# A change to a kernel

A Trainium2 kernel in Tile. Each change is traced through the code before it is run; then its result is given, and at the end why.

## The inputs

From the reference program:

~~~python
D_MODEL = 1024
BATCH = 1
SEQ = 512
DEPTH = 2
N_BRANCH = 3
BRANCH_WIDTH = 512
HG_HEADS = 8
HG_DK = 128
HG_DV = BRANCH_WIDTH // HG_HEADS
HG_FDIM = HG_HEADS * HG_DK
HG_CHUNK = 64
HG_MIN_FORGET = 1e-6
DIL_GROUPS = ((128, 1), (512, 4), (2048, 16))
DIL_HEADS = 8
DIL_HEAD_DIM = BRANCH_WIDTH // DIL_HEADS
ALIBI_MAX_BIAS = 8.0
MASK_VALUE = -1e30
MLA_HEADS = 4
MLA_NOPE = 128
MLA_ROPE = 64
MLA_V = BRANCH_WIDTH // MLA_HEADS
MLA_Q_RANK = 384
MLA_KV_RANK = 256
MLA_Q_BLOCK = 128
ROPE_THETA = 10000.0
LN_EPS = 1e-5
RMS_EPS = 1e-6
DEEPNORM_ALPHA = (2 * DEPTH) ** 0.25
DEEPNORM_BETA = (8 * DEPTH) ** -0.25
N_IN = sum(n for _, n in IN_SPLITS)
kernel_name = 'hybrid_hgrn2_dilated_mla_encoder'
F32 = jnp.float32
_drawn_inputs = setup_inputs
def setup_inputs(seed: int = 0) -> dict:
    key = jax.random.key(seed)
    ks = jax.random.split(key, 16)
    n = jax.random.normal
    L = DEPTH
    return {
        'x': n(ks[0], (BATCH, SEQ, D_MODEL), F32),
        'positions': jnp.broadcast_to(jnp.arange(SEQ, dtype=jnp.int32)[None, :], (BATCH, SEQ)),
        'w_in': n(ks[1], (L, D_MODEL, N_IN), F32) * D_MODEL ** -0.5,
        'b_in': n(ks[2], (L, N_IN), F32) * 0.02,
        'hg_lb_fwd': n(ks[3], (L, HG_FDIM), F32) * 0.5,
        'hg_lb_bwd': n(ks[4], (L, HG_FDIM), F32) * 0.5,
        'hg_norm': 1.0 + 0.01 * n(ks[5], (L, BRANCH_WIDTH), F32),
        'mla_q_norm': 1.0 + 0.01 * n(ks[6], (L, MLA_Q_RANK), F32),
        'mla_kv_norm': 1.0 + 0.01 * n(ks[7], (L, MLA_KV_RANK), F32),
        'w_uq': n(ks[8], (L, MLA_Q_RANK, MLA_HEADS * (MLA_NOPE + MLA_ROPE)), F32) * MLA_Q_RANK ** -0.5,
        'w_ukv': n(ks[9], (L, MLA_KV_RANK, MLA_HEADS * (MLA_NOPE + MLA_V)), F32) * MLA_KV_RANK ** -0.5,
        'w_branch': n(ks[10], (L, N_BRANCH, BRANCH_WIDTH, D_MODEL), F32) * (DEEPNORM_BETA * BRANCH_WIDTH ** -0.5),
        'w_out': n(ks[11], (L, D_MODEL, D_MODEL), F32) * (DEEPNORM_BETA * D_MODEL ** -0.5),
        'ln_g': 1.0 + 0.01 * n(ks[12], (L, D_MODEL), F32),
        'ln_b': 0.01 * n(ks[13], (L, D_MODEL), F32),
    }
def setup_inputs(seed=0):
    import zlib
    import numpy as np
    out = dict(_drawn_inputs(seed))
    spreads = {}
    factors = {'b_in': 8.0,
     'hg_lb_fwd': 8.0,
     'hg_lb_bwd': 8.0,
     'hg_norm': 8.0,
     'mla_q_norm': 8.0,
     'mla_kv_norm': 8.0,
     'w_uq': 8.0,
     'w_ukv': 7.394,
     'ln_g': 4.068,
     'ln_b': 3.873}
    for name, (base, spread) in spreads.items():
        noise = np.random.default_rng([zlib.crc32(name.encode()), seed]).standard_normal(out[name].shape)
        drawn = base * np.exp(spread * noise) if base else spread * noise
        out[name] = jnp.asarray(drawn.astype(out[name].dtype))
    for name, factor in factors.items():
        out[name] = (out[name] * factor).astype(out[name].dtype)
    return out
~~~

## The kernel

This version passes the check below. Parts that the changes do not touch are left out, as marked.

~~~python
from contextlib import ExitStack
import numpy as np
import concourse.bass as bass
import concourse.tile as tile
from concourse import mybir
from concourse._compat import with_exitstack
F32 = mybir.dt.float32
F32R = mybir.dt.float32r
I32 = mybir.dt.int32
U8 = mybir.dt.uint8
AF = mybir.ActivationFunctionType
ALU = mybir.AluOpType
AX = mybir.AxisListType
PSUM = bass.MemoryType.PSUM
DRAM = bass.MemoryType.DRAM
D = 1024
S = 512
DEPTH = 2
KT = D // 128
NT = S // 128
HG_HEADS = 8
DIL_HEADS = 8
MLA_HEADS = 4
ALPHA = float((2 * DEPTH) ** 0.25)
QK_SCALE = float((128 + 64) ** -0.5)
LN_EPS = 1e-5
RMS_EPS = 1e-6
MIN_FORGET = 1e-6
MASKED = 1e30
KEY_SCALE = 2.0 ** -40
BUFS = {"a2": 16, "f2": 8, "acc": 8, "a4": 4, "f4": 6}
C_HQ, C_FF, C_FB, C_HI, C_HG = 0, 1024, 2048, 3072, 3584
C_DQ = (4096, 5632, 7168)
C_DK = (4608, 6144, 7680)
C_DV = (5120, 6656, 8192)
C_DG, C_CQ, C_CKV, C_KR, C_MG, C_MERGE = 8704, 9216, 9600, 9856, 9920, 10432
HG_LEVELS = (8, 16, 32, 64)
PI = float(np.pi)
def bias_col(c):
    return c // 128 if c <= C_KR else 78 + (c - C_MG) // 128
N_BIAS = 106
P_HGN, P_QN, P_KVN = 106, 110, 113
N_PAR = 115
def slopes():
    n = 3 * DIL_HEADS
    return np.asarray(2.0 ** (-8.0 * (np.arange(n) + 1) / n), dtype=np.float32)
def host_tables():
    i = np.arange(128)
    masks = np.zeros((128, len(HG_LEVELS), 128), np.int32)
    for n, m in enumerate(HG_LEVELS):
        a, b = i[:, None], i[None, :]
        masks[:, n, :] = (a // (2 * m) == b // (2 * m)) & (a // m != b // m)
    ident = np.eye(128, dtype=np.float32)
    big = np.float32(MASKED)
    c = np.arange(256)
    rel = np.abs(c[None, :] - 64 - i[:, None])
    mid = np.where(rel <= 64, rel.astype(np.float32), big)
    q3 = np.where(i < 64, 64 + i, i - 64)
    rel = np.abs(i[None, :] - q3[:, None])
    end = np.where(rel <= 64, rel.astype(np.float32), big)
    rel = np.abs(i[None, :] - i[:, None])
    g1 = np.where(rel <= 64, (4 * rel).astype(np.float32), big)
    ratio = 2.0 ** (-8.0 / 3.0)
    g2 = np.where(rel % 4 == 0, (4 * rel * ratio).astype(np.float32), big)
    sl = slopes()
    qs = np.zeros((128, 3, 4), np.float32)
    for g in range(3):
        for hp in range(4):
            for half in range(2):
                ref = sl[(min(g, 1)) * DIL_HEADS + 2 * hp + half]
                qs[64 * half:64 * half + 64, g, hp] = -(64.0 ** -0.5) / ref
    inv = np.float32(1.0) / (10000.0 ** (np.arange(32) / 32)).astype(np.float32)
    inv = np.tile(inv, 4)[:, None]
    consts = np.concatenate(
        [ident, mid, end, g1, g2, qs.reshape(128, 12), inv, np.ones((128, 1), np.float32)], axis=1
    ).astype(np.float32)
    return np.ascontiguousarray(consts), np.ascontiguousarray(masks.reshape(128, -1))
W_BLOCKS = {}
def _w_blocks():
# ... lines 80 to 99 left out
WARM = 2
ROT = ((0, 0, 64), (64, 32, 32), (96, 0, 32))
TM_BIAS = {C_HI: 0, C_DV[0]: 1, C_DV[1]: 2, C_DV[2]: 3}
# ... lines 103 to 105 left out
    blocks = np.empty((DEPTH, len(W_BLOCKS), 128, 1024), f)
# ... lines 107 to 141 left out
        for d, c, wd in ROT:
# ... lines 143 to 151 left out
    consts, masks = host_tables()
# ... lines 153 to 157 left out
N_CONST = 782
def fap(ap, off, dims):
    return bass.AP(ap.tensor, ap.offset + off, [list(ap.ap[0])] + [list(d) for d in dims])
def bcast(ap, dims):
    return bass.AP(ap.tensor, ap.offset, [list(ap.ap[0])] + [list(d) for d in dims])
@with_exitstack
def tile_encoder(ctx: ExitStack, tc: tile.TileContext, x, xt, positions, blocks, wuq, wuh, par_in, brow, lbp,
                 ln_g, ln_b, consts, masks, out):
    nc = tc.nc
    V, A = nc.vector, nc.scalar
    cst = ctx.enter_context(tc.tile_pool(name="cst", bufs=1))
    xp = ctx.enter_context(tc.tile_pool(name="xp", bufs=1))
    wraw = ctx.enter_context(tc.tile_pool(name="wraw", bufs=2))
    wsp = ctx.enter_context(tc.tile_pool(name="wsp", bufs=3))
    t2p = ctx.enter_context(tc.tile_pool(name="t2p", bufs=1))
    t4p = ctx.enter_context(tc.tile_pool(name="t4p", bufs=1))
    t8p = ctx.enter_context(tc.tile_pool(name="t8p", bufs=3))
    sm = ctx.enter_context(tc.tile_pool(name="sm", bufs=2))
    dram = ctx.enter_context(tc.tile_pool(name="dram", bufs=2, space=DRAM))
    ps_mm = ctx.enter_context(tc.tile_pool(name="ps_mm", bufs=4, space=PSUM))
    ps_at = ctx.enter_context(tc.tile_pool(name="ps_at", bufs=3, space=PSUM))
    ps_o = ctx.enter_context(tc.tile_pool(name="ps_o", bufs=1, space=PSUM))
    def t2(name, dt=F32, tag="a2"):
        return t2p.tile([128, 512], dt, tag=tag, bufs=BUFS[tag], name=name)
    def t4(name, dt=F32, tag="f4"):
        return t4p.tile([128, 2, 512], dt, tag=tag, bufs=BUFS[tag], name=name)
    def mm_bank(name):
        return ps_mm.tile([128, 512], F32, tag="mm", name=name)
    def at_bank(name):
        return ps_at.tile([128, 512], F32, tag="at", name=name)
    def o_bank(name):
        return ps_o.tile([128, 512], F32, tag="o", name=name)
    def after(first, *before):
        for b in before:
            tc.add_manual_dep(first.ins, b.ins.name, mybir.DependencyInfo(
                mybir.DependencyClass.Sync, mybir.DependencyReason.DATA), reason="together")
    con = cst.tile([128, N_CONST], F32, name="con")
    mask = cst.tile([128, len(HG_LEVELS) * 128], U8, name="mask")
    ident = con[:, O_ID:O_ID + 128]
    one_col = con[:, O_ONE:O_ONE + 1]
    def split(src, name, dst=None):
        if dst is None:
            dst = (t2(name + "h", F32R), t2(name + "l", F32R))
        hi, lo = dst
        A.copy(hi, src)
        V.tensor_tensor(lo, src, hi.bitcast(F32), ALU.subtract)
        return hi, lo
    def rsqrt(v, n, name):
        ti = sm.tile([128, n], I32, tag=f"rq_i{n}", name=name + "i")
        y = sm.tile([128, n], F32, tag=f"rq_y{n}", name=name + "y")
        t = sm.tile([128, n], F32, tag=f"rq_t{n}", name=name + "t")
        h = sm.tile([128, n], F32, tag=f"rq_h{n}", name=name + "h")
        V.tensor_scalar(ti, v.bitcast(I32), 1, None, ALU.logical_shift_right)
        V.tensor_scalar(y.bitcast(I32), ti, -1.0, 1597463007.0, ALU.mult, ALU.add)
        V.tensor_scalar(h, v, -0.5, None, ALU.mult)
        for _ in range(3):
# ... lines 214 to 217 left out
    def w_split(raw, name, eng=None):
        hi = wsp.tile(list(raw.shape), F32R, tag="whi", name=name + "h")
        lo = wsp.tile(list(raw.shape), F32R, tag="wlo", name=name + "l")
        A.copy(hi, raw)
        (eng or nc.gpsimd).tensor_tensor(lo, raw, hi.bitcast(F32), ALU.subtract)
        return hi, lo
    def w_load(src, shape, name):
        raw = wraw.tile([128] + list(shape), F32, tag="raw", name=name + "r")
        nc.sync.dma_start(fap(raw, 0, [[1, int(np.prod(shape))]]), src)
        return raw
    def w_chunk(l, key, shape, name):
        hgrn = key[0] == "tm" or key[0] == "fm" and key[1] < C_HG
        return w_split(w_load(blocks[l, W_BLOCKS[key]], shape, name), name, V if hgrn else None)
    def w_in_fm(l, c0):
        return w_chunk(l, ("fm", c0), (KT, 128), f"w{l}_{c0}")
    PASSES = ((0, 0), (0, 1), (1, 0))
    def mm3(ps, lhs, rhs, kt, late=False):
        steps = [(a, b, k) for a, b in PASSES for k in range(kt)]
        if late:
            steps.sort(key=lambda t: (t[2], t[1]))
        for n, (a, b, k) in enumerate(steps):
            nc.tensor.matmul(ps, lhs(a, k), rhs(b, k), start=n == 0, stop=n == 3 * kt - 1)
    def fm(xs, name, lhs, kt=KT, late=False):
        ps = mm_bank(name)
        mm3(ps, lhs, lambda b, k: xs[b][k], kt, late)
        return ps
    def tm(chunks, xs, name, residues=False):
        banks = [mm_bank(f"{name}_{tt}") for tt in range(NT)]
        for j, w in enumerate(chunks):
            for tt, ps in enumerate(banks):
                toks = slice(tt, None, 4) if residues else slice(tt * 128, tt * 128 + 128)
                steps = [(a, b, k) for a, b in ((0, 0), (1, 0), (0, 1)) for k in range(2)]
                for n, (a, b, k) in enumerate(steps):
                    nc.tensor.matmul(ps, xs[a][2 * j + k][:, toks], w[b][:, k],
                                     start=j == 0 and n == 0, stop=j == 3 and n == 5)
        return banks
    def rope_tables():
        cos = cst.tile([128, S], F32, name="cos")
        sin = cst.tile([128, S], F32, name="sin")
        krt = cst.tile([128, S], F32, name="krt")
# ... lines 258 to 264 left out
        def rnd(o, i, scale):
            V.tensor_scalar(o, i, scale, magic, ALU.mult, ALU.add)
            V.tensor_scalar(o, o, -magic, None, ALU.add)
        def frac_(o):
            rnd(w, o, 1.0)
            V.tensor_tensor(o, o, w, ALU.subtract)
        first = True
        src = ang
# ... lines 273 to 311 left out
    PI_LO = float(np.nextafter(np.float32(np.pi), np.float32(0)))
    def lower_bounds():
        p = cst.tile([128, 2, 2, 8], F32, name="lbp")
        e = cst.tile([128, 2, 2, 8], F32, name="lbe")
        m = cst.tile([128, 2, 8], F32, name="lbm")
# ... lines 317 to 325 left out
        lb = cst.tile([128, 2, 2, 8], F32, name="lb")
        oml = cst.tile([128, 2, 2, 8], F32, name="oml")
# ... lines 328 to 333 left out
    xh = xp.tile([128, KT, S], F32R, name="xh")
    xl = xp.tile([128, KT, S], F32R, name="xl")
    def xparts():
        return ([xh[:, k] for k in range(KT)], [xl[:, k] for k in range(KT)])
    def transpose_x(src, tt):
        for half in range(2):
            ps = at_bank(f"xps{tt}_{half}")
            for k in range(4):
                kk = 4 * half + k
                nc.tensor.transpose(ps[:, k * 128:k * 128 + 128], src[:, kk * 128:kk * 128 + 128], ident)
            v = ps.rearrange("p (k t) -> p k t", k=4)
            dst = (slice(None), slice(4 * half, 4 * half + 4), slice(tt * 128, tt * 128 + 128))
            A.copy(xh[dst], v)
            V.tensor_tensor(xl[dst], v, xh[dst].bitcast(F32), ALU.subtract)
    zeros = t2("zeros")
    V.memset(zeros, 0.0)
    A.copy(sm.tile([128, 1], F32, tag="nm", name="warm"), zeros[:, 0:1])
    def load_x(k):
        raw = t2(f"x0_{k}")
        nc.sync.dma_start(raw, xt[k])
        split(raw, None, (xh[:, k], xl[:, k]))
    FIRST = (C_HQ, C_FF, C_FB)
    first_raw, first_w = [], []
    for half in range(2):
        ks = slice(4 * half, 4 * half + 4)
        for i, c in enumerate(FIRST):
            if not half:
                first_raw.append(wraw.tile([128, KT, 128], F32, tag="raw", name=f"w0_{c}r") if i else
                                 fap(t4(f"w0_{c}r", tag="a4"), 0, [[128, KT], [1, 128]]))
                first_w.append([wsp.tile([128, KT, 128], F32R, tag=t, name=f"w0_{c}{t}") for t in ("whi", "wlo")])
            raw, (hi, lo) = first_raw[i], first_w[i]
            nc.sync.dma_start(fap(raw[:, ks], 0, [[1, 512]]), blocks[0, W_BLOCKS["fm", c], :, 512 * half:512 * half + 512])
            A.copy(hi[:, ks], raw[:, ks])
            V.tensor_tensor(lo[:, ks], raw[:, ks], hi[:, ks].bitcast(F32), ALU.subtract)
            if not i:
                for k in range(4 * half, 4 * half + 4):
                    load_x(k)
    nc.sync.dma_start(con, consts)
    mask_i = fap(t4("mask_i", I32), 0, [[1, len(HG_LEVELS) * 128]])
    nc.sync.dma_start(mask_i, masks)
    V.tensor_copy(mask, mask_i)
    def layer(l, x_src, need_next):
        X = xparts()
        par = cst.tile([128, N_PAR], F32, tag="par", name=f"par{l}")
        npar = cst.tile([128, N_BIAS], F32, tag="npar", name=f"npar{l}")
        hpar = cst.tile([128, N_BIAS], F32, tag="hpar", name=f"hpar{l}")
# ... lines 380 to 383 left out
        def pb(c):
            return par[:, bias_col(c):bias_col(c) + 1]
        def nb(c):
            return npar[:, bias_col(c):bias_col(c) + 1]
        def hb(c):
            return hpar[:, bias_col(c):bias_col(c) + 1]
        pre = {}
        def start_tiles(cs):
            ws = first_w if l == 0 else [w_in_fm(l, c) for c in cs]
            for c in cs:
                pre[c] = mm_bank(f"st{c}_{l}")
            for n in range(WARM if l == 0 else 0):
                nc.tensor.matmul(pre[cs[0]], zeros[:, :128], zeros, start=n == 0, stop=False)
            for half in range(2):
                for c, w in zip(cs, ws):
                    if l == 0:
                        steps = [(a, b, k) for k in range(4 * half, 4 * half + 4) for a, b in PASSES]
# ... lines 401 to 407 left out
        def in_fm(c0, name):
            if c0 in pre:
                return pre.pop(c0)
            w = w_in_fm(l, c0)
            return fm(X, f"{name}{l}", lambda a, k: w[a][:, k])
        def in_tm(c0, name, residues=False):
            dst = t8p.tile([128, NT, 512], F32, tag="t8", name=f"{name}{l}")
            bb = t2(f"{name}b{l}", tag="f2")
            nc.sync.dma_start(bb, bass.AP(brow.tensor, brow.offset + (4 * l + TM_BIAS[c0]) * 512, [[0, 128], [1, 512]]))
            ch = [w_chunk(l, ("tm", c0, j), (2, 512), f"w{l}_{c0}_{j}") for j in range(4)]
            for tt, ps in enumerate(tm(ch, X, f"{name}{l}", residues=residues)):
                V.tensor_tensor(dst[:, tt], ps, bb, ALU.add)
            return dst
        def silu_tile(c0, name, tanh):
            ps = in_fm(c0, name)
            s = t2(f"{name}s{l}", tag="f2")
            if tanh:
                z = t2(f"{name}z{l}")
                A.activation(s, ps, AF.Tanh, bias=hb(c0), scale=0.5)
                V.tensor_scalar(z, ps, pb(c0), 0.5, ALU.add, ALU.mult)
                V.scalar_tensor_tensor(s, s, 1.0, z, ALU.add, ALU.mult)
            else:
                A.activation(s, ps, AF.Sigmoid, bias=pb(c0))
                V.scalar_tensor_tensor(s, ps, pb(c0), s, ALU.add, ALU.mult)
            return s
        def rms_rstd(sq, width, name):
            ps = at_bank(f"{name}ms{l}")
            for tt in range(NT):
                nc.tensor.matmul(ps[:, tt:tt + 1], sq[:, tt * 128:tt * 128 + 128], one_col,
                                 start=tt == 0, stop=tt == NT - 1, skip_group_check=True)
            ms = sm.tile([128, NT], F32, tag="rms_v", name=f"{name}v{l}")
            V.tensor_scalar(ms, ps[:, :NT], 1.0 / width, RMS_EPS, ALU.mult, ALU.add)
            return rsqrt(ms, NT, f"{name}rs{l}")
        def rms_spread(rs, name):
            pb_ = at_bank(f"{name}rb{l}")
            for tt in range(NT):
                nc.tensor.matmul(pb_[:, tt * 128:tt * 128 + 128], bcast(rs[:, tt:tt + 1], [[0, 128]]), ident,
                                 start=tt == 0, stop=tt == NT - 1, skip_group_check=True)
            return pb_
# ... lines 447 to 459 left out
        def normalized(cs, rs, pcol, name):
            rb = rms_spread(rs, name)
            parts = []
            for i, c in enumerate(cs):
                V.scalar_tensor_tensor(c, c, par[:, pcol + i:pcol + i + 1], rb, ALU.mult, ALU.mult)
                t = t4(f"{name}n{i}_{l}", F32R)
                split(c, None, (t[:, 0], t[:, 1]))
                parts.append(t)
            return [[t[:, a] for t in parts] for a in range(2)]
        def mla_compress():
# ... lines 470 to 478 left out
            ks = cst.tile([128, S], F32R, tag="krs", name=f"krs{l}")
# ... lines 480 to 483 left out
        def mla_rope(cq):
            wr = w_split(w_load(wuq[l], (3, 2, 128), f"uqr{l}"), f"uqr{l}")
            px = [fm(cq, f"x{j}_{l}", lambda a, k, j=j: wr[a][:, k, j], kt=3, late=True)
                  for j in range(2)]
            r, t = t4(f"rq_{l}"), t4(f"rt_{l}", tag="a4")
            V.tensor_tensor(r[:, 0], px[0], cosT, ALU.mult)
            V.tensor_tensor(t[:, 1], px[0], sinT, ALU.mult)
            V.tensor_tensor(t[:, 0], px[1], sinT, ALU.mult)
            V.tensor_tensor(r[:, 1], px[1], cosT, ALU.mult)
            V.tensor_tensor(r[:, 0], r[:, 0], t[:, 0], ALU.subtract)
            V.tensor_tensor(r[:, 1], r[:, 1], t[:, 1], ALU.add)
            return r
        def mla_values(ckv):
            v = t8p.tile([128, NT, 512], F32, tag="t8", name=f"mv{l}")
# ... lines 498 to 522 left out
        def mla_head(h, prep, kr, v, gate):
# ... lines 524 to 526 left out
            for qt in range(NT):
# ... lines 528 to 534 left out
                st = sm.tile([128, 3], F32, tag="mst", name=f"mst{h}{qt}_{l}")
# ... lines 536 to 557 left out
        def hgrn_gates(h):
# ... lines 559 to 562 left out
            V.scalar_tensor_tensor(q, ps, pb(c), q, ALU.add, ALU.mult)
            fr = t4(f"fr{h}_{l}")
            kk = t4(f"kk{h}_{l}")
            for d, c in ((0, C_FF + 128 * h), (1, C_FB + 128 * h)):
                ps = in_fm(c, f"hf{d}{h}")
                f = fr[:, 1 - d]
                A.activation(f, ps, AF.Sigmoid, bias=pb(c))
                A.activation(kk[:, d], ps, AF.Sigmoid, bias=nb(c), scale=-1.0)
                om, lo_ = oml[:, l, d, h:h + 1], lb[:, l, d, h:h + 1]
                A.activation(f, f, AF.Identity, bias=lo_, scale=om)
                A.mul(kk[:, d], kk[:, d], omk[:, l, d, h:h + 1])
            V.tensor_scalar(fr, fr, MIN_FORGET, None, ALU.max)
            return q, fr, kk
        def hgrn_levels(h, g, v):
            q, fr, kk = g
            qq = t4(f"qq{h}_{l}", tag="a4")
            nc.gpsimd.tensor_tensor(qq, bcast(q, [[0, 2], [1, S]]), fr, ALU.mult)
            f2 = t2(f"f2{h}_{l}")
            base, R, foff = fap(fr, 0, [[1, 2 * S]]), S, 0
            a = None
            yield
            m = 1
            while m < 128:
                if m == 4:
                    rc = fap(f2, 0, [[1, 2 * R]])
                    V.reciprocal(rc, fap(base, 0, [[1, 2 * R]]))
                    a, z = t2(f"ha{h}_{l}"), t2(f"hz{h}_{l}")
                    for d, dst in ((0, a), (1, z)):
                        kd, qd = t2(f"hk{d}{h}_{l}"), t2(f"hq{d}{h}_{l}")
                        for t, src, plain in ((kd, kk[:, d], m * d), (qd, qq[:, 1 - d], m - m * d)):
                            scaled = m - plain
                            A.copy(fap(t, plain, [[2 * m, R // 2], [1, m]]),
                                   fap(src, plain, [[2 * m, R // 2], [1, m]]))
                            nc.gpsimd.tensor_tensor(
                                fap(t, scaled, [[2 * m, R // 2], [1, m]]),
                                fap(src, scaled, [[2 * m, R // 2], [1, m]]),
                                fap(rc, R * (1 - d) + scaled // m, [[2, R // 2], [0, m]]), ALU.mult)
                        sc = at_bank(f"hs{h}_{d}_{l}")
                        for w in range(NT):
                            ws = slice(w * 128, w * 128 + 128)
                            nc.tensor.matmul(sc[:, ws], kd[:, ws], qd[:, ws], start=True, stop=True)
                        A.copy(dst, sc)
                        sgn = 1 - 2 * d
                        nc.gpsimd.affine_select(dst, dst, pattern=[[0, NT], [sgn, 128]], compare_op=ALU.is_ge,
                                                fill=0.0, base=0, channel_multiplier=-sgn)
                    V.tensor_tensor(a, a, z, ALU.add)
                elif m > 4:
                    sc = at_bank(f"hs{h}_{m}_{l}")
                    kc = t2(f"kc{h}_{m}_{l}")
                    A.copy(fap(kc, 0, [[2 * m, R // 2], [m, 2], [1, m]]),
                           fap(kk, 0, [[2 * m, R // 2], [S + m, 2], [1, m]]))
                    for w in range(NT):
                        nc.tensor.matmul(sc[:, w * 128:w * 128 + 128], kc[:, w * 128:w * 128 + 128],
                                         fap(qq, w * 128, [[2 * m, 64 // m], [S + m, 2], [1, m]]),
                                         start=True, stop=True)
                    n = HG_LEVELS.index(m)
                    ready = [V.copy_predicated(a, bcast(mask[:, n * 128:n * 128 + 128], [[0, 4], [1, 128]]), sc)]
                dims = [[S + m, 2], [2 * m, R // 2], [1, m]]
                qf = fap(base, 1, [[R - 1, 2], [2, R // 2], [0, m]])
                kf = fap(base, R + 1, [[-(R + 1), 2], [2, R // 2], [0, m]])
                V.tensor_tensor(fap(qq, 0, dims), fap(qq, 0, dims), qf, ALU.mult)
                V.tensor_tensor(fap(kk, 0, dims), fap(kk, 0, dims), kf, ALU.mult)
                dst, foff = (f2, 0) if m == 1 else (fap(fr, 0, [[1, 2 * S]]), foff)
                nf = fap(dst, foff, [[R // 2, 2], [1, R // 2]])
                V.tensor_tensor(nf, fap(base, 0, [[R, 2], [2, R // 2]]), fap(base, 1, [[R, 2], [2, R // 2]]),
                                ALU.mult)
                base, R = dst[:, foff:], R // 2
                foff = 0 if m == 1 else foff + 2 * R
                m *= 2
                yield
            st = at_bank(f"hst{h}_{l}")
            kts = []
            for d, blocks in ((0, (0, 1, 2)), (1, (1, 2, 3))):
                tr = at_bank(f"hkt{h}{d}_{l}")
                for j, b in enumerate(blocks):
                    nc.tensor.transpose(tr[:, j * 128:j * 128 + 128], kk[:, d, b * 128:b * 128 + 128], ident)
                kt_ = t2(f"hkt{h}{d}_{l}")
                A.copy(kt_[:, :384], tr[:, :384])
                kts.append(kt_)
            yield
            n = 0
            for d, blocks in ((0, (0, 1, 2)), (1, (1, 2, 3))):
                for j, b in enumerate(blocks):
                    nc.tensor.matmul(st[:, n * 64:n * 64 + 64], kts[d][:, j * 128:j * 128 + 128],
                                     v[:, b, 64 * h:64 * h + 64], start=n == 0, stop=n == 5, skip_group_check=True)
                    n += 1
            s = t2(f"hS{h}_{l}")
            V.tensor_copy(s[:, 0:64], st[:, 0:64])
            V.tensor_copy(s[:, 320:384], st[:, 320:384])
            for j in (1, 2):
                last = V.scalar_tensor_tensor(s[:, 64 * j:64 * j + 64], s[:, 64 * j - 64:64 * j],
                                              base[:, R + j:R + j + 1], st[:, 64 * j:64 * j + 64], ALU.mult, ALU.add)
            ready.append(last)
            for j in (1, 0):
                c = 192 + 64 * j
                last = V.scalar_tensor_tensor(s[:, c:c + 64], s[:, c + 64:c + 128], base[:, j + 1:j + 2],
                                              st[:, c:c + 64], ALU.mult, ALU.add)
            ready.append(last)
            yield a, s, qq, ready
        def hgrn_pair(hp, parts, v):
            o = o_bank(f"ho{hp}_{l}")
            n = 0
            for w in range(NT):
                ws = slice(w * 128, w * 128 + 128)
                for what in range(3):
                    if (what == 1 and w == 0) or (what == 2 and w == 3):
                        continue
                    for i, (a, s, qq, ready) in enumerate(parts):
                        if what == 0:
                            c = 128 * hp + 64 * i
                            lhs, rhs = v[:, w, c:c + 64], a[:, ws]
                        elif what == 1:
                            lhs, rhs = s[:, 64 * (w - 1):64 * w], qq[:, 1, ws]
                        else:
                            lhs, rhs = s[:, 192 + 64 * w:256 + 64 * w], qq[:, 0, ws]
                        m = nc.tensor.matmul(o[64 * i:64 * i + 64, ws], lhs, rhs, start=n < 2,
                                             stop=w == 3 and what == 1, skip_group_check=True)
                        if n == 0:
                            after(m, *parts[0][3], *parts[1][3])
                        n += 1
            oc = t2(f"hoc{hp}_{l}", tag="acc")
            A.mul(oc, o, 1.0 / KEY_SCALE)
            sq = t2(f"hsq{hp}_{l}", tag="acc")
            A.activation(sq, o, AF.Square, scale=1.0 / KEY_SCALE)
            if hp == 0:
                squares.append(sq)
            else:
                V.tensor_tensor(squares[0], squares[0], sq, ALU.add)
            return oc
        def hgrn_out(os, gates):
            rb = rms_spread(rms_rstd(squares[0], 512, "hg"), "hg")
            res = []
            for hp in range(4):
                y = os[hp]
                V.scalar_tensor_tensor(y, y, par[:, P_HGN + hp:P_HGN + hp + 1], rb, ALU.mult, ALU.mult)
                V.tensor_tensor(y, y, gates[hp], ALU.mult)
                res.append(split(y, f"ya{hp}{l}"))
            return res
# ... lines 701 to 718 left out
        def dil_scores(hp, qk):
            q0, k0, q1, k1, q2, k2 = qk
            sl = slopes()
            stat = sm.tile([128, 2, 2, 4], F32, tag="dst", name=f"dst{hp}_{l}")
            other = sm.tile([128, 2, 2, 4], F32, tag="dso", name=f"dso{hp}_{l}")
# ... lines 724 to 727 left out
            tab_b = con[:, O_G12:O_G12 + 256]
            def biased_min(dst, ps, tab, slope, acc):
                return V.tensor_tensor_reduce(dst, ps, tab, float(slope), 3.0e38, ALU.add, ALU.min, acc)
            pr = [slice(64 * i, 64 * i + 64) for i in range(2)]
            reads = []
            def pair(name, products, minima):
                sc = [at_bank(f"{name}{i}_{l}") for i in range(2)]
                first = products(sc)
                if reads:
                    after(first, reads[-2])
                if len(reads) > 2:
                    after(first, reads[-3])
                for i in range(2):
                    reads.append(minima(i, sc[i]))
            def products_a(jp):
                def go(sc):
                    first = None
                    for j in (2 * jp, 2 * jp + 1):
                        o_ = [t[:, (j % 2) * 256:(j % 2) * 256 + 256] for t in sc]
                        if j < 3:
                            ops = [(slice(0, 128), 256, slice(64 + 128 * j, 192 + 128 * j),
                                    slice(128 * j, 128 * j + 256))]
                        else:
                            ops = [(slice(0, 64), 128, slice(448, 512), slice(384, 512)),
                                   (slice(64, 128), 128, slice(0, 64), slice(0, 128))]
                        for rows, wd, qs, ks in ops:
                            for i in range(2):
                                m = nc.tensor.matmul(o_[i][rows, :wd], q0[pr[i], qs], k0[pr[i], ks], start=True,
                                                     stop=True)
                                first = first or m
                    return first
                return go
            def minima_a(jp):
                def go(i, ps):
                    for j in (2 * jp, 2 * jp + 1):
                        wd = 256 if j < 3 else 128
                        last = biased_min(za[i][:, 256 * j:256 * j + wd],
                                          ps[:, (j % 2) * 256:(j % 2) * 256 + wd], tab_mid if j < 3 else tab_end,
                                          sl[2 * hp + i], stat[:, 0, i, j:j + 1])
                    return last
                return go
            def products_b(rp):
                def go(sc):
                    first = None
                    for r in (2 * rp, 2 * rp + 1):
                        rs = slice(128 * r, 128 * r + 128)
                        for g, (q_, k_) in enumerate(((q1, k1), (q2, k2))):
                            c = (r % 2) * 256 + 128 * g
                            for i in range(2):
                                m = nc.tensor.matmul(sc[i][:, c:c + 128], q_[pr[i], rs], k_[pr[i], rs], start=True,
                                                     stop=True)
                                first = first or m
                    return first
                return go
            def minima_b(rp):
                def go(i, ps):
                    for r in (2 * rp, 2 * rp + 1):
                        last = biased_min(zb[i][:, 256 * r:256 * r + 256],
                                          ps[:, (r % 2) * 256:(r % 2) * 256 + 256], tab_b, sl[8 + 2 * hp + i],
                                          stat[:, 1, i, r:r + 1])
                    return last
                return go
            for jp in range(2):
                pair(f"dsa{hp}{jp}", products_a(jp), minima_a(jp))
            da = dram.tile([576, 2], F32, tag="da", name=f"da{hp}_{l}")
            db = dram.tile([512, 2], F32, tag="db", name=f"db{hp}_{l}")
# ... lines 794 to 802 left out
            return stat, other, za, zb
        def by_residue(buf, src, dst, i):
            nc.sync.dma_start(buf[64:576, i:i + 1].rearrange("(j p) o -> p (j o)", p=128), src[:, 0, i])
            nc.sync.dma_start(dst[16:128, 1, i], buf[64:512, i:i + 1].rearrange("(p r) o -> p (r o)", r=4))
            nc.sync.dma_start(dst[0:16, 1, i], buf[512:576, i:i + 1].rearrange("(p r) o -> p (r o)", r=4))
        def dil_exp(hp, scores, behind):
            stat, other, za, zb = scores
            den = sm.tile([128, 2, 2, 4], F32, tag="dden", name=f"dden{hp}_{l}")
# ... lines 811 to 822 left out
            dd = dram.tile([576, 2], F32, tag="dd", name=f"dd{hp}_{l}")
# ... lines 824 to 826 left out
        def dil_values(hp, exps, vs, gate):
            other, den, za, zb = exps
            o = o_bank(f"do{hp}_{l}")
            n_pv = [0]
            def pv(cols, lhs, rhs, last=False):
                for i in range(2):
                    hs = slice(128 * hp + 64 * i, 128 * hp + 64 * i + 64)
                    m = nc.tensor.matmul(o[64 * i:64 * i + 64, cols], lhs(hs), rhs(i), start=n_pv[0] < 2, stop=last,
                                         skip_group_check=True)
                    if n_pv[0] in (0, 16):
                        after(m, *copies)
                    n_pv[0] += 1
            def transposed(z, pieces, name):
                pts = []
                for i in range(2):
                    tr = at_bank(f"{name}{i}_{l}")
                    for n in pieces:
                        nc.tensor.transpose(tr[:, (n % 4) * 128:(n % 4) * 128 + 128], z[i][:, n * 128:n * 128 + 128],
                                            ident)
                    pt = t2(f"{name}p{i}_{l}")
                    wd = 128 * len(pieces)
                    copies.append((A.copy if i else V.tensor_copy)(pt[:, :wd], tr[:, :wd]))
                    pts.append(pt)
                return pts
# ... lines 851 to 879 left out
        def merge_gate(n, dt_, g=None):
            c = C_MERGE + n * D + 128 * dt_
            ps = in_fm(c, f"mg{n}{dt_}")
            g = t2(f"mg{n}{dt_}_{l}", tag="f2") if g is None else g
            A.activation(g, ps, AF.Tanh, bias=hb(c), scale=0.5)
            V.tensor_scalar(g, g, 0.5, 0.5, ALU.mult, ALU.add)
            return g
        def merge_branch(n, dp, y, gates):
            ys = ([p[0] for p in y], [p[1] for p in y])
            wb = w_chunk(l, ("br", n, dp), (4, 256), f"wb{n}{dp}_{l}")
            for j in range(2):
                dt_, g = 2 * dp + j, gates[j]
                ps = fm(ys, f"br{n}{dt_}_{l}", lambda a, k: wb[a][:, k, 128 * j:128 * j + 128], kt=4, late=True)
                if acc[dt_] is None:
                    acc[dt_] = t2(f"acc{dt_}_{l}", tag="acc")
                    V.tensor_tensor(acc[dt_], g, ps, ALU.mult)
                else:
                    V.tensor_tensor(g, g, ps, ALU.mult)
                    V.tensor_tensor(acc[dt_], acc[dt_], g, ALU.add)
        def merge(n, dp, y, gates=None):
            merge_branch(n, dp, y, gates or [merge_gate(n, 2 * dp + j) for j in range(2)])
        start_tiles(FIRST)
        if l == 0:
            shared["lb"] = lower_bounds()
        lb, oml, omk = shared["lb"]
        G = {0: hgrn_gates(0), 1: hgrn_gates(1)}
# ... lines 906 to 909 left out
        os_, vs, squares = [], [], []
        for hp in range(4):
            both = [hgrn_levels(h, G.pop(h), hv) for h in (2 * hp, 2 * hp + 1)]
            parts = [None]
            while None in parts:
                parts = [next(g) for g in both]
            os_.append(hgrn_pair(hp, parts, hv))
            if hp < 3:
                for h in (2 * hp + 2, 2 * hp + 3):
                    G[h] = hgrn_gates(h)
            if hp < 2:
                vs.append(in_tm(C_DV[hp], f"dv{hp}", residues=hp > 0))
        hg = [silu_tile(C_HG + 128 * i, f"hgg{i}", False) for i in range(4)]
        qk, _ = dil_qk(0)
        ya = hgrn_out(os_, hg)
        vs.append(in_tm(C_DV[2], "dv2", residues=True))
        yb = []
        dg = silu_tile(C_DG, "dg0", True)
        for hp in range(4):
            scores = dil_scores(hp, qk)
            if hp < 3:
                qk, behind = dil_qk(hp + 1)
                dg_next = silu_tile(C_DG + 128 * (hp + 1), f"dg{hp + 1}", True)
            else:
                cq, ckv, kr, behind = mla_compress()
            exps = dil_exp(hp, scores, behind)
            if hp < 2:
                merge(0, 2 * hp, ya)
                merge(0, 2 * hp + 1, ya)
            yb.append(dil_values(hp, exps, vs, dg))
            dg = dg_next
        cq = normalized(*cq, P_QN, "cq")
        ckv = normalized(*ckv, P_KVN, "ckv")
        mgate = {h: silu_tile(C_MG + 128 * h, f"mg{h}", True) for h in range(2)}
        early = [merge_gate(1, j) for j in range(2)]
        rq = mla_rope(cq)
# ... lines 946 to 954 left out
        held = [t8p.tile([128, NT, 512], F32, tag="t8", name=f"mgc{i}_{l}") for i in range(2)]
# ... lines 956 to 960 left out
        ms = ([p[0] for p in mm], [p[1] for p in mm])
        res, stats = [], []
        for tt in range(NT):
# ... lines 964 to 966 left out
            stats.append(sm.tile([128, 4, 6], F32, tag=f"bn{tt}", name=f"bn{tt}_{l}"))
        lng, lnb = t4(f"lng{l}"), t4(f"lnb{l}")
        for t, src in ((lng, ln_g), (lnb, ln_b)):
            nc.sync.dma_start(t, bass.AP(src.tensor, src.offset + l * D, [[0, 128], [512, 2], [1, 512]]))
        wo = []
        for n in range(8):
            name = f"wo{n}_{l}"
            if n < 3:
                big = t8p.tile([128, 2, 2, 512], F32R, tag="t8", name=name)
# ... lines 976 to 993 left out
        x_next = dram.tile([S, D], F32, tag="xn", bufs=1, name=f"xn{l}") if need_next else None
        def residual(tt, cb, prod):
            r = res[tt].rearrange("p a b -> p (a b)")[:, 256 * cb:256 * cb + 256]
            V.scalar_tensor_tensor(r, r, ALPHA, prod, ALU.mult, ALU.add)
            V.bn_stats(stats[tt][:, cb], r)
        def norm(tts):
            n = len(tts)
            mv_ = sm.tile([128, n, 2], F32, tag=f"mv{n}", name=f"mv{tts[0]}_{l}")
            for j, tt in enumerate(tts):
                V.bn_aggr(mv_[:, j], stats[tt])
            ve = sm.tile([128, n], F32, tag=f"ve{n}", name=f"ve{tts[0]}_{l}")
            V.tensor_scalar(ve, mv_[:, :, 1], LN_EPS, None, ALU.add)
            rs = rsqrt(ve, n, f"lnr{tts[0]}_{l}")
            for j, tt in enumerate(tts):
                r = res[tt].rearrange("p a b -> p (a b)")
                tail = tt == NT - 1
                for c in (slice(0, 512), slice(512, 1024)) if tail else (slice(0, 1024),):
                    gain = lng.rearrange("p a b -> p (a b)")[:, c]
                    if tail and c.start == 0:
                        nm = sm.tile([128, 1], F32, tag="nm", name=f"nm{tt}_{l}")
# ... lines 1014 to 1022 left out
                if x_next is not None:
                    transpose_x(r, tt)
                    nc.sync.dma_start(x_next[tt * 128:tt * 128 + 128, :], r)
        def product(ps, tt, half, kps, cols=slice(0, 512)):
            steps = [(kp, a, b, k) for kp in kps for a, b in ((0, 0), (1, 0), (0, 1)) for k in range(2)]
            for kp, a, b, k in steps:
                nc.tensor.matmul(ps, ms[a][2 * kp + k][:, tt * 128:tt * 128 + 128], wo[4 * half + kp][b][k][:, cols],
                                 start=(kp, a, b, k) == (0, 0, 0, 0), stop=(kp, a, b, k) == (3, 0, 1, 1))
# ... lines 1031 to 1050 left out
    src = x
    for l in range(DEPTH):
        src = layer(l, src, l + 1 < DEPTH)
_OUTS = [((1, 512, 1024), 'float32')]
def kernel(**inputs):
# ... lines 1056 to 1062 left out
    for name, a in laid_out(**inputs).items():
        a = _np.ascontiguousarray(a)
        arrays[f"in_{name}_dram"] = a
        args.append(nc.dram_tensor(f"in_{name}_dram", a.shape, _mybir.dt.from_np(a.dtype), kind="ExternalInput").ap())
    for i, (shape, dtype) in enumerate(_OUTS):
        dt = _mybir.dt.from_np(_np.dtype(dtype))
        args.append(nc.dram_tensor(f"out_{i}_dram", shape, dt, kind="ExternalOutput").ap())
# ... lines 1070 to 1075 left out
~~~

## The check

Each version is built for the chip and then run in the instruction-level simulator with its race detector on. The run must end, and the outputs must be finite and agree with the reference within bounds. A version can fail by a data race, a semaphore race, a deadlock, NaN or inf, wrong values, a read of memory that it has not written, or a refusal by the build. The simulator fills memory that was never written with NaN and refuses most reads of bytes that still belong to an earlier tile. Tile gives a tile its slot at its first write; tiles of one tag take their slots in the order in which the code first writes them, while other ready work may be reordered; a deadlock over slots is found when the kernel is built.

## Change 1, to the kernel above

~~~diff
--- before.py
+++ after.py
@@ -34,8 +34,9 @@
 C_DK = (4608, 6144, 7680)
 C_DV = (5120, 6656, 8192)
 C_DG, C_CQ, C_CKV, C_KR, C_MG, C_MERGE = 8704, 9216, 9600, 9856, 9920, 10432
-HG_LEVELS = (8, 16, 32, 64)
+HG_MASKS = ((8,), (16,), (32, 64))
 PI = float(np.pi)
+HALVES = [(slice(64 * i, 64 * i + 64), slice(c + 64 * i, c + 64 * i + 64)) for c in range(0, S, 128) for i in range(2)]
 def bias_col(c):
     return c // 128 if c <= C_KR else 78 + (c - C_MG) // 128
 N_BIAS = 106
@@ -46,10 +47,11 @@
     return np.asarray(2.0 ** (-8.0 * (np.arange(n) + 1) / n), dtype=np.float32)
 def host_tables():
     i = np.arange(128)
-    masks = np.zeros((128, len(HG_LEVELS), 128), np.int32)
-    for n, m in enumerate(HG_LEVELS):
+    masks = np.zeros((128, len(HG_MASKS), 128), np.int32)
+    for n, ms in enumerate(HG_MASKS):
         a, b = i[:, None], i[None, :]
-        masks[:, n, :] = (a // (2 * m) == b // (2 * m)) & (a // m != b // m)
+        for m in ms:
+            masks[:, n, :] |= (a // (2 * m) == b // (2 * m)) & (a // m != b // m)
     ident = np.eye(128, dtype=np.float32)
     big = np.float32(MASKED)
     c = np.arange(256)
@@ -192,7 +194,7 @@
             tc.add_manual_dep(first.ins, b.ins.name, mybir.DependencyInfo(
                 mybir.DependencyClass.Sync, mybir.DependencyReason.DATA), reason="together")
     con = cst.tile([128, N_CONST], F32, name="con")
-    mask = cst.tile([128, len(HG_LEVELS) * 128], U8, name="mask")
+    mask = cst.tile([128, len(HG_MASKS) * 128], U8, name="mask")
     ident = con[:, O_ID:O_ID + 128]
     one_col = con[:, O_ONE:O_ONE + 1]
     def split(src, name, dst=None):
@@ -369,7 +371,7 @@
                 for k in range(4 * half, 4 * half + 4):
                     load_x(k)
     nc.sync.dma_start(con, consts)
-    mask_i = fap(t4("mask_i", I32), 0, [[1, len(HG_LEVELS) * 128]])
+    mask_i = fap(t4("mask_i", I32), 0, [[1, len(HG_MASKS) * 128]])
     nc.sync.dma_start(mask_i, masks)
     V.tensor_copy(mask, mask_i)
     def layer(l, x_src, need_next):
@@ -587,36 +589,55 @@
                     rc = fap(f2, 0, [[1, 2 * R]])
                     V.reciprocal(rc, fap(base, 0, [[1, 2 * R]]))
                     a, z = t2(f"ha{h}_{l}"), t2(f"hz{h}_{l}")
-                    for d, dst in ((0, a), (1, z)):
+                    kds, qds, made = [], [], []
+                    for d in range(2):
                         kd, qd = t2(f"hk{d}{h}_{l}"), t2(f"hq{d}{h}_{l}")
                         for t, src, plain in ((kd, kk[:, d], m * d), (qd, qq[:, 1 - d], m - m * d)):
                             scaled = m - plain
-                            A.copy(fap(t, plain, [[2 * m, R // 2], [1, m]]),
-                                   fap(src, plain, [[2 * m, R // 2], [1, m]]))
-                            nc.gpsimd.tensor_tensor(
+                            made.append(A.copy(fap(t, plain, [[2 * m, R // 2], [1, m]]),
+                                               fap(src, plain, [[2 * m, R // 2], [1, m]])))
+                            made.append(nc.gpsimd.tensor_tensor(
                                 fap(t, scaled, [[2 * m, R // 2], [1, m]]),
                                 fap(src, scaled, [[2 * m, R // 2], [1, m]]),
-                                fap(rc, R * (1 - d) + scaled // m, [[2, R // 2], [0, m]]), ALU.mult)
-                        sc = at_bank(f"hs{h}_{d}_{l}")
-                        for w in range(NT):
-                            ws = slice(w * 128, w * 128 + 128)
-                            nc.tensor.matmul(sc[:, ws], kd[:, ws], qd[:, ws], start=True, stop=True)
-                        A.copy(dst, sc)
+                                fap(rc, R * (1 - d) + scaled // m, [[2, R // 2], [0, m]]), ALU.mult))
+                        kds.append(kd)
+                        qds.append(qd)
+                    banks = [at_bank(f"hs{h}_{d}_{l}") for d in range(2)]
+                    first = None
+                    for d in range(2):
+                        for rows, at in HALVES:
+                            mat = nc.tensor.matmul(banks[d][rows, at], kds[d][:, at], qds[d][:, at], start=True,
+                                                   stop=True)
+                            first = first or mat
+                    after(first, *made)
+                    for d, dst in ((0, a), (1, z)):
+                        A.copy(dst, banks[d])
                         sgn = 1 - 2 * d
                         nc.gpsimd.affine_select(dst, dst, pattern=[[0, NT], [sgn, 128]], compare_op=ALU.is_ge,
                                                 fill=0.0, base=0, channel_multiplier=-sgn)
                     V.tensor_tensor(a, a, z, ALU.add)
                 elif m > 4:
-                    sc = at_bank(f"hs{h}_{m}_{l}")
+                    if m < 64:
+                        sc = at_bank(f"hs{h}_{m}_{l}")
                     kc = t2(f"kc{h}_{m}_{l}")
-                    A.copy(fap(kc, 0, [[2 * m, R // 2], [m, 2], [1, m]]),
-                           fap(kk, 0, [[2 * m, R // 2], [S + m, 2], [1, m]]))
-                    for w in range(NT):
-                        nc.tensor.matmul(sc[:, w * 128:w * 128 + 128], kc[:, w * 128:w * 128 + 128],
-                                         fap(qq, w * 128, [[2 * m, 64 // m], [S + m, 2], [1, m]]),
-                                         start=True, stop=True)
-                    n = HG_LEVELS.index(m)
-                    ready = [V.copy_predicated(a, bcast(mask[:, n * 128:n * 128 + 128], [[0, 4], [1, 128]]), sc)]
+                    made = A.copy(fap(kc, 0, [[2 * m, R // 2], [m, 2], [1, m]]),
+                                  fap(kk, 0, [[2 * m, R // 2], [S + m, 2], [1, m]]))
+                    def products(m=m, sc=sc, kc=kc):
+                        first = None
+                        for n, (rows, at) in enumerate(HALVES):
+                            if m < 64:
+                                to, rhs = at, fap(qq, at.start, [[2 * m, 32 // m], [S + m, 2], [1, m]])
+                            else:
+                                c = at.start + 64 * (1 - 2 * (n % 2))
+                                to = slice(c, c + 64)
+                                rhs = qq[:, 1 - n % 2, to]
+                            mat = nc.tensor.matmul(sc[rows, to], kc[:, at], rhs, start=True, stop=True)
+                            first = first or mat
+                        return first
+                    yield [made], products
+                    if m != 32:
+                        n = [m in ms for ms in HG_MASKS].index(True)
+                        ready = [V.copy_predicated(a, bcast(mask[:, n * 128:n * 128 + 128], [[0, 4], [1, 128]]), sc)]
                 dims = [[S + m, 2], [2 * m, R // 2], [1, m]]
                 qf = fap(base, 1, [[R - 1, 2], [2, R // 2], [0, m]])
                 kf = fap(base, R + 1, [[-(R + 1), 2], [2, R // 2], [0, m]])
@@ -637,15 +658,21 @@
                 for j, b in enumerate(blocks):
                     nc.tensor.transpose(tr[:, j * 128:j * 128 + 128], kk[:, d, b * 128:b * 128 + 128], ident)
                 kt_ = t2(f"hkt{h}{d}_{l}")
-                A.copy(kt_[:, :384], tr[:, :384])
+                made = A.copy(kt_[:, :384], tr[:, :384])
                 kts.append(kt_)
-            yield
-            n = 0
-            for d, blocks in ((0, (0, 1, 2)), (1, (1, 2, 3))):
-                for j, b in enumerate(blocks):
-                    nc.tensor.matmul(st[:, n * 64:n * 64 + 64], kts[d][:, j * 128:j * 128 + 128],
-                                     v[:, b, 64 * h:64 * h + 64], start=n == 0, stop=n == 5, skip_group_check=True)
-                    n += 1
+            def states():
+                first, n = None, 0
+                for d, blocks in ((0, (0, 1, 2)), (1, (1, 2, 3))):
+                    for j, b in enumerate(blocks):
+                        for i in range(2):
+                            c = j * 128 + 64 * i
+                            mat = nc.tensor.matmul(st[64 * i:64 * i + 64, n * 64:n * 64 + 64], kts[d][:, c:c + 64],
+                                                   v[:, b, 64 * h:64 * h + 64], start=n == 0, stop=n == 5,
+                                                   skip_group_check=True)
+                            first = first or mat
+                        n += 1
+                return first
+            yield [made], states
             s = t2(f"hS{h}_{l}")
             V.tensor_copy(s[:, 0:64], st[:, 0:64])
             V.tensor_copy(s[:, 320:384], st[:, 320:384])
@@ -910,9 +937,14 @@
         os_, vs, squares = [], [], []
         for hp in range(4):
             both = [hgrn_levels(h, G.pop(h), hv) for h in (2 * hp, 2 * hp + 1)]
-            parts = [None]
-            while None in parts:
+            while True:
                 parts = [next(g) for g in both]
+                if parts[0] is None:
+                    continue
+                if len(parts[0]) > 2:
+                    break
+                firsts = [go() for _, go in parts]
+                after(firsts[0], *parts[0][0], *parts[1][0])
             os_.append(hgrn_pair(hp, parts, hv))
             if hp < 3:
                 for h in (2 * hp + 2, 2 * hp + 3):
~~~

### Trace

1. Hunks in order.
- `HG_MASKS` replaces `HG_LEVELS` (3 masks, not 4); `HALVES` is a list of 8 pairs (rows, at).
- `host_tables`: the third mask is the OR of levels 32 and 64.
- `mask` and `mask_i` shrink to 384 columns.
- m == 4: the four tiles `kd`, `qd` (tag a2) are made first; two "at" banks; 8 matmuls per bank into `banks[d][rows, at]`; `after(first, *made)`; then `A.copy(dst, banks[d])` over the whole bank.
- m > 4: `sc` is new only for m < 64, so level 64 reuses the bank of level 32; the matmuls move into `products`, which the driver calls; `copy_predicated` is skipped at m == 32.
- `states`: each matmul into `st` is split into two of 64 partitions.
- The driver loop calls the yielded closures and adds a manual dependency.

2. `HALVES` by hand. c = 0: (0:64, 0:64), (64:128, 64:128). c = 128: (0:64, 128:192), (64:128, 192:256). c = 384: (0:64, 384:448), (64:128, 448:512). Each 128-column window receives only its two diagonal 64×64 blocks.

3. What does m == 4 write into `banks[d]`? `matmul(banks[d][rows, at], kds[d][:, at], qds[d][:, at])` has K = 128 from partition 0, M = 64, N = 64. The output starts at partition 0 or 64. The Trainium skill, "TensorE: Matmul & The Clock Gate", gives the output's start partition as the column tile, at 0/32/64/96, so the operands are legal; all products share one row tile. After 8 matmuls, partitions 0:64 hold new data in columns 0:64, 128:192, 256:320, 384:448, and partitions 64:128 in the other four ranges. Partitions 0:64 × columns 64:128 and partitions 64:128 × columns 0:64, and the same in each window, are written by nobody under the name `hs{h}_{d}_{l}`. That is half of the 2 KiB × 128 bank.

4. What reads it? `A.copy(dst, banks[d])` reads all 128 × 512 elements. Before the change `sc[:, ws]` covered the bank in 4 full writes; now half of the bytes read were never written by this tile. Does `start=True` clear them? The Trainium skill, "PSUM — Partial Sum Buffer", states that first_mm clears only the written-bits and that unwritten bytes keep their old data. So the bytes are old or never written.

5. Does a later line discard them? `affine_select` with `pattern=[[0, NT], [sgn, 128]]`, `channel_multiplier=-sgn` keeps column ≥ partition for d = 0: partition 0, column 64 is kept in `a`. For d = 1 partition 64, column 0 is kept in `z`. `V.tensor_tensor(a, a, z, ALU.add)` carries both on. The third mask at level 64 is true where a // 128 == b // 128 and a // 64 != b // 64, exactly these blocks, so `copy_predicated` at m == 64 overwrites them in `a`. The values would be repaired, but the reads in step 4 come first and stand.

6. What state do the bytes have at the first such read? Tag "at" has 3 slots. In layer 0 the printed code uses no `at_bank` before `hgrn_levels`: `transpose_x` runs only in `norm`, the gates use `mm_bank`. The printed lines of `hgrn_gates` take none; lines 559 to 562, 906 to 909 and `lower_bounds` are left out. First writes: `hs0_0` slot 1, `hs0_1` slot 2, `hs1_0` slot 3, all fresh, so their holes read as NaN. `hs1_1` is the fourth tile and takes the slot of `hs0_0` or `hs0_1`, whose written blocks lie at the same diagonal positions; its holes are still never-written bytes. The same holds through `hs0_8` to `hs1_32`. A first read of unwritten memory is thus certain at `A.copy(a, banks[0])` for h = 0.

7. When do the holes belong to another tile? At m == 64 `sc[rows, to]` fills the off-diagonal blocks of `hs0_32` and `hs1_32`; then `hst0`, `hkt00`, `hkt01` write columns 0:384 on all 128 partitions, partitions 0:64 × columns 64:128 among them. For hp = 1, `hs2_0` takes one of these slots, and `A.copy(dst, banks[0])` reads bytes that still belong to `hkt` or `hst`. The simulator refuses that read. This is certain on every schedule, as all 3 slots have by then held such tiles.

8. Levels 8 and 16. `products` writes `sc[rows, at]`, diagonal blocks only; `rhs` has 32 // m × 2 × m = 64 columns: m = 8 gives 4×2×8, m = 16 gives 2×2×16. `V.copy_predicated(a, mask, sc)` names the whole `sc` as input. The mask is 0 in the holes, so no value passes, but the access pattern spans the same unwritten half: a second place for the fault of steps 6 and 7.

9. Levels 32 and 64 in one bank. m = 32: `rhs` is 1×2×32 = 64 columns, diagonal blocks. m = 64, n = 0: c = 64, `to` = 64:128, `rhs = qq[:, 1, 64:128]`; n = 1: c = 64 − 64 = 0, `rhs = qq[:, 0, 0:64]`; n = 7: c = 448 − 64 = 384. The old pattern `[S + m, 2]` took `qq[:, 0, 0:64]` then `qq[:, 1, 64:128]`, which agrees. Every matmul has `start=True, stop=True` and overwrites; clearing bits leaves data. The bank is then fully written, and mask 2 selects the level-32 and level-64 positions, which are disjoint. `products` at m = 32 is traced by the driver before the generator resumes and scales `qq` and `kk`, so the reads precede those writes. This part is sound.

10. Slots. At m == 4 generator 0 traces its whole block, generator 1 follows; `hs1_1` waits for the copy out of a bank of h = 0, which depends on nothing later. At m = 32 to 64 two banks stay live of 3. After m = 64 both `copy_predicated` are traced before `hkt00`. `st` is first written in `states`, after all four `hkt` banks, each freed by its `A.copy`; two `st` then fit. The dependency `after(firsts[0], ...)` points at copies traced earlier, whose transposes precede `firsts[0]`. Tag a2, 16 slots: per head q at most, `f2`, `a`, `z`, four `kd`/`qd` = 8, 16 for two heads; `z` and `a` get slots only after the matmuls, and h = 0 frees five without help from h = 1. `zeros` is freed after the warm-up. No cycle appears.

11. `states`. `start=n == 0` holds for i = 0 and i = 1: quadrants 0–1 and 2–3 are each cleared once, later columns find clear bits and overwrite. Columns 0:384 are written on all partitions, and `s` reads 0:64, 64:192, 192:320, 320:384. Covered.

12. Driver. Yields are None (start, end of each level), a 2-tuple, or the final 4-tuple; `len(parts[0]) > 2` breaks on the last. `ready` is set at m = 8, 16, 64 with n = 0, 1, 2, inside the 384 mask columns. Both generators run in step.

13. Ranking. No build refusal, deadlock or race follows from the steps. The first fault is `A.copy(dst, banks[d])` over half-written PSUM. In hp = 0 of layer 0 it may surface only as NaN inside `a` and `z`, later overwritten per step 5; if a finiteness check stops there, the label could be NaN, though the cause is the unwritten read. At hp = 1 the read of an earlier tile's bytes is certain and refused. The forecast is a failure by a read of memory that this tile has not written.

Verdict before the run: it reads memory that it has not written, or goes out of bounds (chance of passing: 5 in 100).

### Result

The version read memory that it had not written, or went out of bounds.

~~~text
RuntimeError: Attempt to read data for psum tensor hs0_0_0_609 (id: 11) accessed memory that's partially uninitialized
~~~

## Trying a fix

Steps 3, 4 and 6 found it: `hs0_0_0` is head 0, direction 0, layer 0, and "partially uninitialized" is the half-written bank under `A.copy(dst, banks[d])`. Step 8 names the same slip at levels 8 and 16. Repair: read only diagonal blocks, with zeros elsewhere in `dst`.

~~~diff
--- before.py
+++ after.py
@@ -578,4 +578,6 @@
         def hgrn_levels(h, g, v):
             q, fr, kk = g
+            def diag(t, i):
+                return t.rearrange("p (w c) -> p w c", w=NT)[64 * i:64 * i + 64, :, 64 * i:64 * i + 64]
             qq = t4(f"qq{h}_{l}", tag="a4")
             nc.gpsimd.tensor_tensor(qq, bcast(q, [[0, 2], [1, S]]), fr, ALU.mult)
@@ -612,5 +614,7 @@
                     after(first, *made)
                     for d, dst in ((0, a), (1, z)):
-                        A.copy(dst, banks[d])
+                        V.memset(dst, 0.0)
+                        for i in range(2):
+                            A.copy(diag(dst, i), diag(banks[d], i))
                         sgn = 1 - 2 * d
                         nc.gpsimd.affine_select(dst, dst, pattern=[[0, NT], [sgn, 128]], compare_op=ALU.is_ge,
@@ -638,5 +642,12 @@
                     if m != 32:
                         n = [m in ms for ms in HG_MASKS].index(True)
-                        ready = [V.copy_predicated(a, bcast(mask[:, n * 128:n * 128 + 128], [[0, 4], [1, 128]]), sc)]
+                        if m < 32:
+                            for i in range(2):
+                                c = n * 128 + 64 * i
+                                V.copy_predicated(diag(a, i),
+                                                  bcast(mask[64 * i:64 * i + 64, c:c + 64], [[0, 4], [1, 64]]),
+                                                  diag(sc, i))
+                        else:
+                            ready = [V.copy_predicated(a, bcast(mask[:, n * 128:n * 128 + 128], [[0, 4], [1, 128]]), sc)]
                 dims = [[S + m, 2], [2 * m, R // 2], [1, m]]
                 qf = fap(base, 1, [[R - 1, 2], [2, R // 2], [0, m]])
~~~

Every PSUM read at levels 4, 8 and 16 now names only blocks that `HALVES` wrote. The memset covers `a` and `z`, so `affine_select` and the sum read written bytes, and level 64 replaces the zeros from a fully written bank. No tile is added and first writes keep their order. The risks are the new half-partition views, the memset taking its slot earlier, and a race in the untested `states` or driver that the first fault hid. Chance of passing: 77 in 100.

The patched version passed the check.

The run confirms that the check accepts the block-wise reads, and that `states` and the driver loop raise no second fault in it; the patched version was not run on a chip. No hunk was tested alone. The patch cures the read and keeps the 64×64 products. It adds one whole-tile `V.memset` per `dst`, which each `A.copy` into that tile must wait for, and splits the copies of level 4 and the masked writes of levels 8 and 16 in two. The printed code shows no other half-written bank being read whole.

## Why change 1 failed

The deciding rule comes from the check: a read of memory that the version has not written, by a copy such as this `A.copy`, is refused, whatever a later line does with the values. The matmuls over `HALVES` write 8 blocks of 64×64, or 32768 of the bank's 65536 elements. Before the change, four full `sc[:, ws]` writes covered the bank.

By the code, only the checker objects (not run on a chip). `affine_select` and `V.tensor_tensor(a, a, z, ALU.add)` keep stale values in their own positions, and the level-64 part of the third mask overwrites exactly those positions at m == 64, before `hgrn_pair` reads `a`. The patch therefore changes which bytes are read, not the values of `a` that `hgrn_pair` gets.

The trace in hindsight. Steps 3 and 4 decided it. The first result settles the doubt of step 13, and the words "read as NaN" in step 6 do not hold: the read was refused at once, not carried on as NaN, so the stale-tile read of step 7 was not reached. Step 6 rested on left-out lines for the fresh slots, and the word "uninitialized" fits it. Step 10 took the tag of `q` from left-out lines; the patched version, which makes the same tiles in the same order of first writes, met no deadlock. The fault of step 8 was not reached by the failing version, and the patched version lacks it. Its pass also bears out steps 9, 11 and 12 as far as the check goes.

To carry over. When the writes that filled a tile, such as the matmuls into a PSUM bank, are cut into smaller blocks, map the partitions × columns that are written and compare them with the full access pattern of every reader of that tile. Include whole-tile copies and masked copies, because a later mask or overwrite does not make the read covered.
